# A change to a kernel

A Trainium2 kernel in Tile for eight cores. Each change is traced through the code before it is run; then its result is given, and at the end why.

## The inputs

From the reference program:

~~~python
D_MODEL = 1024
BATCH = 1
SEQ = 512
DEPTH = 2
N_A_LAYERS = DEPTH // 2
N_B_LAYERS = DEPTH - N_A_LAYERS
GDN_HEADS = 8
GDN_DK = 128
GDN_DV = 128
D_QK = GDN_HEADS * GDN_DK
D_VA = GDN_HEADS * GDN_DV
GDN_CONV_CH = 2 * D_QK + D_VA
GDN_IN = 2 * D_QK + 2 * D_VA + 2 * GDN_HEADS
CONV_WIDTH = 4
CHUNK = 64
MLA_HEADS = 8
Q_LORA = 512
KV_LORA = 256
D_NOPE = 128
D_ROPE = 64
D_V = 128
ROPE_THETA = 10000.0
Q_BLOCK = 128
N_EXPERTS = 64
TOP_K = 8
N_GROUPS = 8
TOPK_GROUPS = 4
D_EXPERT = 256
D_SHARED = 256
ROUTED_SCALE = 2.5
EXPERT_BLOCK = 128
DN_ALPHA = (2 * DEPTH) ** 0.25
DN_BETA = (8 * DEPTH) ** -0.25
EPS = 1e-6
LN_EPS = 1e-5
F32 = jnp.float32
kernel_name = 'yoco_gdn_mla_moe_deepnorm'
~~~

The reference program's inputs, by name, type and shape, before any split over the cores:

~~~text
x: bfloat16 [1, 512, 1024]
a_w_in: bfloat16 [1, 1024, 4112]
a_conv_w: bfloat16 [1, 4, 3072]
a_A_log: bfloat16 [1, 8]
a_dt_bias: bfloat16 [1, 8]
a_onorm_w: bfloat16 [1, 128]
a_w_out: bfloat16 [1, 1024, 1024]
b_w_dq: bfloat16 [1, 1024, 512]
b_qnorm_w: bfloat16 [1, 512]
b_w_uq: bfloat16 [1, 512, 1536]
b_w_o: bfloat16 [1, 1024, 1024]
kv_w_dkv: bfloat16 [1024, 320]
kv_norm_w: bfloat16 [256]
kv_w_ukv: bfloat16 [256, 2048]
ln1_g: bfloat16 [2, 1024]
ln1_b: bfloat16 [2, 1024]
ln2_g: bfloat16 [2, 1024]
ln2_b: bfloat16 [2, 1024]
moe_w_router: bfloat16 [2, 1024, 64]
moe_router_bias: bfloat16 [2, 64]
moe_w_gate: bfloat16 [2, 64, 1024, 256]
moe_w_up: bfloat16 [2, 64, 1024, 256]
moe_w_down: bfloat16 [2, 64, 256, 1024]
moe_ws_gate: bfloat16 [2, 1024, 256]
moe_ws_up: bfloat16 [2, 1024, 256]
moe_ws_down: bfloat16 [2, 256, 1024]
~~~

## The kernel

This version passes the check below. Parts that the changes do not touch are left out, as marked.

~~~python
import ml_dtypes
import numpy as np
from concourse import mybir
import concourse.bass as bass
from concourse.kernels.custom_comms.mesh import (
    tile_mesh_allgather_device,
    tile_mesh_alltoall_device,
)
AXES = ("core_a", "core_b", "hbm")
GROUPS = [list(range(8))]
DT = mybir.dt
BF, F16, F32 = DT.bfloat16, DT.float16, DT.float32
Alu = mybir.AluOpType
AF = mybir.ActivationFunctionType
AX = mybir.AxisListType
ALPHA = 4.0 ** 0.25
EPS = 1e-6
LN_EPS = 1e-5
NEG = -1e30
NBUF = 6
CAPS = (96, 112)
AHEAD = ({0: ((5, "u"), (5, "d")), 1: ((6, "g"), (6, "u")), 2: ((6, "d"),), 3: ((7, "g"),), 4: ((7, "u"),)},
         {0: ((5, "u"), (5, "d")), 2: ((6, "g"), (6, "u")), 3: ((6, "d"),), 4: ((7, "g"),), 5: ((7, "u"),)})
def input_shard_spec():
    return {
        "a_A_log": (None, AXES),
        "a_dt_bias": (None, AXES),
        "b_w_uq": (None, None, AXES),
        "kv_w_ukv": (None, AXES),
        "moe_w_gate": (None, AXES, None, None),
        "moe_w_up": (None, AXES, None, None),
        "moe_w_down": (None, AXES, None, None),
    }
def _mask_pack():
    p = np.arange(128)
    j, i = p[:, None], p[None, :]
    m_eq = np.where(i >= j, 0.0, NEG)
    m_el = np.where(i > j, 0.0, NEG)
    m_ca = np.where(i <= j, 0.0, NEG)
    lv = []
    for l in range(7):
        b = 1 << l
        lv.append(-((j // (2 * b) == i // (2 * b)) & ((j // b) % 2 == 0) & ((i // b) % 2 == 1)).astype(np.float32))
    return np.concatenate([m_ca, m_eq, m_el] + lv, 1).astype(ml_dtypes.bfloat16)
def _sel_pack():
    p = np.arange(24)
    sel = [np.repeat((p % 8 == n)[:, None].astype(np.float32), 128, 1) for n in range(8)]
    return np.concatenate(sel + [-t for t in sel[4:]], 1).astype(ml_dtypes.bfloat16)
def _parity_pack():
    p, r = np.arange(128)[:, None], np.arange(8)[None, :]
    return np.where(p // 64 == r % 2, 2.5, 0.0).astype(np.float32)
def _rope_pack():
    inv = 1.0 / (10000.0 ** (np.arange(0, 64, 2, dtype=np.float32) / 64))
    ang = (np.arange(512, dtype=np.float32)[:, None] * inv[None, :]).astype(np.float32)
    cos, sin = np.cos(ang).T, np.sin(ang).T
    return np.concatenate([cos, cos, -sin, sin], 0).astype(np.float32)
def kernel(tc, ins, outs):
    nc = tc.nc
    V, S, G, T, D = nc.vector, nc.scalar, nc.gpsimd, nc.tensor, nc.sync
    pid_d = nc.sync.partition_id()
    pid_v = nc.vector.partition_id()
    pid_g = nc.gpsimd.partition_id()
    def bc(ap, shape):
        return ap.to_broadcast(shape)
    def wview(t):
        return t.rearrange("(k p) c -> p k c", p=128)
    with tc.sbuf_pool(name="main", bufs=1) as pool, tc.psum_pool(name="ps", bufs=4) as psum:
        uid = [0]
        SYNC = mybir.DependencyInfo(mybir.DependencyClass.Sync, mybir.DependencyReason.DATA)
        def load(out, in_, after=None, **kw):
            i = D.dma_start(out=out, in_=in_, **kw)
            if after is not None:
                tc.add_manual_dep(i.ins, after.ins.name, SYNC, reason="keep bulk loads off the exchanges")
            return i
        def sb(shape, dt, name):
            return pool.tile(shape, dt, name=name)
        one_tag = [False]
        def ps(shape=(128, 512), dt=F32, tag=None):
            uid[0] += 1
            tag = tag or ("ps" if one_tag[0] else ("ps", "pp", "pq", "pp")[uid[0] % 4])
            return psum.tile(list(shape), dt, name="ps%d" % uid[0], tag=tag, bufs=4 if tag == "pp" else 2)
        def warm(n, after=None, rhs=None):
            w = ps(tag="pp")
            for i in range(n):
                mm = T.matmul(w[:], lhsT=id_bf[:], rhs=lvm[:, 0:4, :] if rhs is None else rhs, start=True, stop=True)
                if i == 0 and after is not None:
                    tc.add_manual_dep(mm.ins, after.ins.name, SYNC, reason="PE clock")
        S.preload_act_table_set("natural_log_exp_and_others")
        x_tok = pool.tile([128, 4, 1024], BF, name="x_tok", tag="xa")
# ... lines 90 to 93 left out
        wq = pool.tile([128, 8, 4, 128], BF, name="w_in_qkvz", tag="yr")
        def load_w(n):
            D.dma_start(out=wq[:, :, n, :], in_=w_in[:, :, bass.ds(pid_d * 128 + n * 1024, 128)])
# ... lines 97 to 123 left out
        w_out = pool.tile([128, 8, 1024], BF, name="w_out", tag="wo")
        D.dma_start(out=w_out[:], in_=wview(ins["a_w_out"][0]))
        lnrow = sb([70, 128], BF, "lnrow")
        for n, nm in enumerate(["ln1_g", "ln1_b", "ln2_g", "ln2_b"]):
# ... lines 128 to 131 left out
        def load_shared(l, after=None):
            o = moe_w[l]
            o["router"] = pool.tile([128, 8, 64], BF, name="w_router%d" % l, tag="router")
            load(o["router"][:], wview(ins["moe_w_router"][l]), after)
            o["rbias"] = pool.tile([128, 64], BF, name="rbias%d" % l)
            load(o["rbias"][:], ins["moe_router_bias"][l:l + 1, :].to_broadcast([128, 64]), after)
            o["sg"] = pool.tile([128, 8, 256], BF, name="sg%d" % l, tag="sg")
            o["su"] = pool.tile([128, 8, 256], BF, name="su%d" % l, tag="su")
            o["sd"] = pool.tile([128, 2, 1024], BF, name="sd%d" % l, tag="sd")
# ... lines 141 to 144 left out
        def load_gu(l, e, after=None, after_u=None):
            gu = pool.tile([128, 8, 512], BF, name="gu%d_%d" % (e, l), tag="wgu", bufs=NBUF)
            load(gu[:, :, 0:256], wview(ins["moe_w_gate"][l, e]), after)
            load(gu[:, :, 256:512], wview(ins["moe_w_up"][l, e]), after_u or after)
            moe_w[l]["gu", e] = gu
        def load_part(l, part, after=None):
            e, w = part
            if w == "d":
                load_wd(l, e, after)
                return
            if w == "g":
                moe_w[l]["gu", e] = pool.tile([128, 8, 512], BF, name="gu%d_%d" % (e, l), tag="wgu", bufs=NBUF)
            gu = moe_w[l]["gu", e]
            if w == "g":
                load(gu[:, :, 0:256], wview(ins["moe_w_gate"][l, e]), after)
            else:
                load(gu[:, :, 256:512], wview(ins["moe_w_up"][l, e]), after)
        def load_wd(l, e, after=None):
            wd = pool.tile([128, 2, 1024], BF, name="wd%d_%d" % (e, l), tag="wd", bufs=NBUF)
            load(wd[:], wview(ins["moe_w_down"][l, e]), after)
            moe_w[l]["d", e] = wd
        def load_experts(l, es, after=None):
            for e in es:
                load_gu(l, e, after)
                load_wd(l, e, after)
# ... lines 170 to 220 left out
        xds = [nc.dram_tensor("xdram%d" % l, [512, 1024], F16) for l in range(2)]
        ydram = [nc.dram_tensor("ydram%s" % t, [640, 1024], F16) for t in "ab"]
# ... lines 223 to 230 left out
        def zero_fill(after):
            for t in range(2):
                for a in range(1, 5):
                    load(ydram[t][a * 128:(a + 1) * 128, :], zer[:], after)
        stage = [tc.sbuf_pool(name="gdn", bufs=1)]
        cur = [stage[0].__enter__()]
        def sb(shape, dt, name):
            return cur[0].tile(shape, dt, name=name)
        def next_stage(nm):
            stage[0].__exit__(None, None, None)
            stage[0] = tc.sbuf_pool(name=nm, bufs=1)
            cur[0] = stage[0].__enter__()
        man = tc.manual_schedule(engines={mybir.EngineType.Activation, mybir.EngineType.PE, mybir.EngineType.DVE})
        man.__enter__()
# ... lines 245 to 251 left out
        def proj_mm(n, p, ks):
            for k in ks:
                T.matmul(p[:], lhsT=wq[:, k, n, :], rhs=xT[:, k, :], start=(k == 0), stop=(k == 7))
        def conv_in(n, p):
            pr = cur[0].tile([128, 516], F16, name="proj%d" % n, tag="proj", bufs=2)
            G.memset(pr[:, 0:3], 0.0)
            V.tensor_copy(pr[:, 3:515], p[:])
            return pr
        def conv(n, pr, tag=None, p2=None, ws=range(4)):
            p2 = p2 or ps(tag=tag)
            for w in ws:
                T.matmul(p2[:], lhsT=diag[:, n, w, :], rhs=pr[:, w:w + 512], start=(w == 0), stop=(w == 3))
            return p2
        def act_silu(n, p2):
            o = sb([128, 512], F16, "qkv%d" % n)
            S.activation(o[:], p2[:], AF.Silu)
            return o
# ... lines 269 to 323 left out
        sqk = cur[0].tile([128, 512], BF, name="sqk", tag="sq")
# ... lines 325 to 327 left out
        CLR, CKD, CGL, CB = 0, 1, 2, 3
# ... lines 329 to 334 left out
        pEL, pEQ, pRQ = ps(), ps(), ps()
        mbc = lambda n: bc(msk_bf[:, n:n + 1, :], [128, 4, 128])
        T.matmul(pEL[:], lhsT=id_bf[:], rhs=mbc(1), start=True, stop=False)
        for c in range(4):
# ... lines 339 to 351 left out
        rn = cur[0].tile([128, 2, 512], F32, name="rn")
# ... lines 353 to 357 left out
        EL = sb([128, 512], F16, "EL")
        EQ = sb([128, 512], F16, "EQ")
        RQ = sb([128, 512], F16, "RQ")
# ... lines 361 to 367 left out
        LT = sb([128, 4, 128], F16, "LT")
# ... lines 369 to 373 left out
        ltall = pool.tile([128, 7, 4, 128], F16, name="ltall", tag="xa")
        lts = []
        def level_mask(l, eng):
            t = ltall[:, l]
            eng.tensor_tensor(t, LT[:], bc(lvm[:, l:l + 1, :], [128, 4, 128]), op=Alu.mult)
            lts.append(t)
        level_mask(0, V)
# ... lines 381 to 389 left out
        def snap(dst, src, l, q, nm, eng):
            t = cur[0].tile([128, 2, 128], F16, name="%s_%d_%d" % (nm, l, q), tag="%s%d" % (nm, q), bufs=2)
            (S.copy if eng is S else eng.tensor_copy)(t[:], src[:])
            dst[q] = t
        for q, h_ in enumerate(halves):
# ... lines 395 to 402 left out
        def z_part(c):
            for k in range(8):
                T.matmul(hold("z", [128, 4, 128])[:, c, :], lhsT=xT[:, k, c * 128:(c + 1) * 128], rhs=wq[:, k, 3, :],
                         start=(k == 0), stop=(k == 7))
        def fill(l, end):
            if l in (2, 4):
                z_part(l - 2 + end)
                if (l, end) == (4, 1):
                    T.matmul(hold("nq")[:], lhsT=one_bf[:], rhs=sqq[:], start=True, stop=True)
            elif l == 3 and end == 0:
                held["vc"] = conv(2, pr2, tag="pq", ws=(0, 1))
            elif l == 3:
# ... lines 415 to 449 left out
        sqq = cur[0].tile([128, 512], BF, name="sqq", tag="sq")
# ... lines 451 to 453 left out
        def hold(nm, shape=(128, 512), dt=F32):
            if nm not in held:
                held[nm] = ps(shape, dt, tag="pq")
            return held[nm]
# ... lines 458 to 460 left out
        kw = pool.tile([128, 4, 128], F16, name="kw", tag="hhi", bufs=2)
        kd = pool.tile([128, 4, 128], F16, name="kd", tag="hhi", bufs=2)
        vb = pool.tile([128, 4, 128], F16, name="vb", tag="hlo", bufs=2)
        attnT = pool.tile([128, 512], F16, name="attnT", tag="hlo", bufs=2)
        eb = lambda n: bc(ecol[:, n, :].unsqueeze(2), [128, 4, 128])
        for l in range(1, 7):
            M1 = [None, None]
            for q in range(2):
                pm = ps([128, 2, 128], tag="ps")
                for i in range(2):
                    T.matmul(pm[:, i, :], lhsT=lts[l][:, q * 2 + i, :], rhs=Tm[q][:, i, :], start=True, stop=True)
                snap(M1, pm, l, q, "M1", S if q and l not in (2, 5) else V)
            fill(l, 0)
            if l in (2, 6):
                side_work(2 if l == 2 else 5)
            for q in range(2):
# ... lines 477 to 483 left out
                if l < 6:
                    snap(Tm, pT_[q], l, q, "Tm", S if l not in (1, 5) else V)
                snap(A, pA[q], l, q, "Am", V if (q == 0 or l < 6) else S)
            fill(l, 1)
            if l not in (2, 5):
                side_work(l)
        one_tag[0] = False
        plr = ps([128, 70], BF)
        T.transpose(plr[:], lnrow[:], id_bf[0:70, 0:70])
        lnpq = pool.tile([128, 70], F32, name="lnpq")
        V.tensor_copy(lnpq[:], plr[:])
        hT = pool.tile([128, 8, 64], F32, name="hT_x", tag="h", bufs=2)
# ... lines 496 to 508 left out
        vn0 = cur[0].tile([128, 128], F16, name="vn0", tag="vn", bufs=2)
        V.tensor_copy(vn0[:], pu[:, 0, :])
        V.tensor_copy(u[:, 1:4, :], pu[:, 1:4, :])
        ogT = pool.tile([128, 512], F16, name="ogT", tag="oT")
# ... lines 513 to 517 left out
        def put_og(c):
            pT = ps([128, 128], F16)
            T.transpose(pT[:], og[:, c, :], id_h[:])
            return S.copy(ogT[:, c * 128:(c + 1) * 128], pT[:])
        pos = []
        def mul_og(c):
            V.scalar_tensor_tensor(og[:, c, :], pos[c][:], rstd[:, c:c + 1], zs[:, c, :], op0=Alu.mult, op1=Alu.mult)
        for c in range(4):
            cs = slice(c * 128, (c + 1) * 128)
            vn = vn0 if c == 0 else cur[0].tile([128, 128], F16, name="vn%d" % c, tag="vn", bufs=2)
# ... lines 528 to 538 left out
            if c < 3:
                S16n = cur[0].tile([128, 128], F16, name="S16_%d" % c, tag="S16_", bufs=2)
                S32n = cur[0].tile([128, 128], F32, name="S32_%d" % c, tag="S32_", bufs=2)
# ... lines 542 to 548 left out
                        put_og(c - 2)
                    V.scalar_tensor_tensor(S32n[:], S32[:], ecol[:, CGL, c:c + 1], pS[:], op0=Alu.mult, op1=Alu.add)
                S16, S32 = S16n, S32n
            else:
                mul_og(2)
                put_og(1)
            S.activation(sq_j[:], po[:], AF.Square, accum_out=ssq[:, c:c + 1])
            S.activation(rstd[:, c:c + 1], ssq[:, c:c + 1], AF.Ln, scale=1.0 / 128, bias=epsc[:, 0:1])
            S.activation(rstd[:, c:c + 1], rstd[:, c:c + 1], AF.Exp, scale=-0.5)
            pos.append(po)
            warm(2 if c == 3 else 1)
        mul_og(3)
        put_og(2)
        warm(1)
        got_a = put_og(3)
        warm(4)
        def exchange_heads(oT, nm):
            rec = pool.tile([128, 8, 64], F16, name="rec_" + nm, tag="rec")
            tile_mesh_alltoall_device(tc, rec[:], oT[:].rearrange("p (s t) -> p s t", s=8), "R p S t -> S p R t",
                                      replica_groups=GROUPS)
            return rec
        def out_proj(rec, w):
            p = ps([128, 8, 64])
            for d in range(8):
                for h in range(8):
                    T.matmul(p[:, d, :], lhsT=w[:, h, d * 128:(d + 1) * 128], rhs=rec[:, h, :],
                             start=(h == 0), stop=(h == 7))
            return p
        def layer_norm(h_prev, p, which, l, nm):
            yh = [cur[0].tile([128, 4, 64], F32, name="y32%d%s" % (q, nm), tag="yh%d" % q) for q in range(2)]
            y16 = [cur[0].tile([128, 4, 64], F16, name="y16%d%s" % (q, nm), tag="y16%d" % q) for q in range(2)]
            ysq = cur[0].tile([128, 8, 64], BF, name="ysq" + nm, tag="ysq")
            st = ps([128, 2, 64])
            for q in range(2):
                hs = slice(q * 4, q * 4 + 4)
                V.scalar_tensor_tensor(yh[q][:], h_prev[:, hs, :], ALPHA, p[:, hs, :], op0=Alu.mult, op1=Alu.add)
                S.activation(ysq[:, hs, :], yh[q][:], AF.Square)
                (V if q else G).tensor_copy(y16[q][:], yh[q][:])
            for d in range(8):
                T.matmul(st[:, 0, :], lhsT=mean_h[:], rhs=y16[d // 4][:, d % 4, :], start=(d == 0), stop=(d == 7))
            for d in range(8):
                T.matmul(st[:, 1, :], lhsT=mean_bf[:], rhs=ysq[:, d, :], start=(d == 0), stop=(d == 7))
            warm(6 if l and which == 0 else 9)
            mu = st[:, 0, :]
            m2 = sb([128, 64], F32, "m2" + nm)
            S.activation(m2[:], mu, AF.Square)
            var = sb([128, 64], F32, "var" + nm)
            rs = sb([128, 64], F32, "rs" + nm)
            hb = [sb([128, 4, 64], BF, "hb%d" % q) for q in range(2)] if which and l else None
            h = pool.tile([128, 8, 64], F32, name="h" + nm, tag="h", bufs=2)
            hi = pool.tile([128, 8, 64], F16, name="hhi" + nm, tag="hhi", bufs=2)
            lo = pool.tile([128, 8, 64], F16, name="hlo" + nm, tag="hlo", bufs=2)
            halves = (slice(0, 4), slice(4, 8))
            b3 = lambda t: bc(t.unsqueeze(1), [128, 4, 64])
            w3 = lambda n, hs: bc(lnp[:, n, l, hs].unsqueeze(2), [128, 4, 64])
            for q in (1, 0):
                V.tensor_tensor(yh[q][:], yh[q][:], b3(mu), op=Alu.subtract)
                if q == 1:
                    V.tensor_tensor(var[:], st[:, 1, :], m2[:], op=Alu.subtract)
            S.activation(rs[:], var[:], AF.Ln, bias=epsc[:, 1:2])
            S.activation(rs[:], rs[:], AF.Exp, scale=-0.5)
            if which == 0:
                S.preload_act_table_set("sigmoid_and_others")
            for q, hs in enumerate(halves):
                (G if q else V).tensor_tensor(yh[q][:], yh[q][:], w3(2 * which, hs), op=Alu.mult)
            for q in range(2):
                V.tensor_tensor(yh[q][:], yh[q][:], b3(rs[:]), op=Alu.mult)
            if which and l:
                for q, hs in enumerate(halves):
                    V.tensor_tensor(hb[q][:], yh[q][:], w3(2 * which + 1, hs), op=Alu.add)
                return hb, None, None
            for q, hs in enumerate(halves):
                V.tensor_tensor(h[:, hs, :], yh[q][:], w3(2 * which + 1, hs), op=Alu.add)
                S.copy(hi[:, hs, :], h[:, hs, :])
            for hs in halves:
                V.tensor_tensor(lo[:, hs, :], h[:, hs, :], hi[:, hs, :], op=Alu.subtract)
            return h, hi, lo
        def moe(l, h, hi, lo):
            W = moe_w[l]
            nm = "m%d" % l
            CAP = CAPS[l]
            MAXP = -(-512 // CAP)
            got_x, idx_i, hu_i = [], [], []
            pxs = [ps([64, 4, 128], F16) for _ in range(2)]
            for d in range(8):
                T.transpose(pxs[d // 4][:, d % 4, :], hi[:, d, :], id_h[:])
            xs = sb([64, 1024], F16, "xs" + nm)
            for q in range(2):
                (V.tensor_copy if q else S.copy)(xs[:, q * 512:(q + 1) * 512], pxs[q][:].rearrange("p a b -> p (a b)"))
            xdram = xds[l]
            grec = sb([128, 8, 8], F16, "grec" + nm)
            block = tc.collective(replica_groups=GROUPS, shared_outs=[xdram[:, :], grec[:]], sems=2)
            cc = block.__enter__()
            x_inc = cc.remote_dma_broadcast_einops(xdram[:, :], xs[:], remote_sem=cc.sems[0],
                                                   repeat="R p f -> S (R p) f")
            pl = ps([128, 64])
            for half in range(2):
                n = 0
                for src in (hi, lo):
                    for d in range(8):
                        T.matmul(pl[half * 64:half * 64 + 64, :], lhsT=src[:, d, :], rhs=W["router"][:, d, :],
                                 start=(n == 0), stop=(n == 15), tile_position=(0, half * 64))
                        n += 1
            sc = sb([128, 64], F32, "sc" + nm)
            S.activation(sc[:], pl[:], AF.Sigmoid)
            S.preload_act_table_set("silu_and_others")
            bi = sb([128, 64], F32, "bi" + nm)
            V.tensor_tensor(bi[:], sc[:], W["rbias"][:], op=Alu.add)
            m8 = sb([128, 8, 8], F32, "m8" + nm)
            for g in range(8):
                V.max(m8[:, g, :], bi[:, g * 8:(g + 1) * 8])
            gs = sb([128, 8], F32, "gs" + nm)
            V.tensor_tensor(gs[:], m8[:, :, 0], m8[:, :, 1], op=Alu.add)
            gm = sb([128, 8], F32, "gm" + nm)
            V.max(gm[:], gs[:])
            gk = sb([128, 8], F32, "gk" + nm)
            V.tensor_scalar(gk[:], gs[:], gm[:, 3:4], 1.0, op0=Alu.is_ge, op1=Alu.subtract)
            mb = sb([128, 8, 8], F32, "mb" + nm)
            V.scalar_tensor_tensor(mb[:], bc(gk[:].unsqueeze(2), [128, 8, 8]), 1e30, bi[:].rearrange("p (g e) -> p g e", g=8),
                                   op0=Alu.mult, op1=Alu.add)
            t8 = sb([128, 8], F32, "t8" + nm)
            V.max(t8[:], mb[:].rearrange("p g e -> p (g e)"))
            wt = sb([128, 64], F32, "wt" + nm)
            ws = sb([128, 1], F32, "ws" + nm)
            V.scalar_tensor_tensor(wt[:], mb[:].rearrange("p g e -> p (g e)"), t8[:, 7:8], sc[:], op0=Alu.is_ge, op1=Alu.mult,
                                   accum_out=ws[:])
            V.tensor_scalar(ws[:], ws[:], 1e-20, None, op0=Alu.add)
            V.reciprocal(ws[:], ws[:])
            gate = sb([128, 64], F16, "gate" + nm)
            got_w = V.tensor_scalar(gate[:], wt[:], ws[:, 0:1], parc[:, 0:1], op0=Alu.mult, op1=Alu.mult)
            g_inc = cc.remote_dma_broadcast_einops(grec[:], gate[:].rearrange("p (s e) -> p s e", s=8),
                                                   remote_sem=cc.sems[1], rearrange="R p S e -> S p R e")
            cc.wait_inc(cc.sems[0], x_inc, acquire=[xdram[:, :]])
            cc.wait_inc(cc.sems[1], g_inc, acquire=[grec[:]])
            block.__exit__(None, None, None)
            pgu = ps([128, 4, 64])
            for m in range(4):
                w = W["sg"] if m < 2 else W["su"]
                for d in range(8):
                    T.matmul(pgu[:, m, :], lhsT=w[:, d, (m % 2) * 128:(m % 2 + 1) * 128], rhs=hi[:, d, :],
                             start=(d == 0), stop=(d == 7))
            sgl = sb([128, 2, 64], F32, "sgl" + nm)
            S.activation(sgl[:], pgu[:, 0:2, :], AF.Silu)
            hs = sb([128, 2, 64], F16, "hs" + nm)
            sul = sb([128, 2, 64], F32, "sul" + nm)
            S.copy(sul[:], pgu[:, 2:4, :])
            G.tensor_tensor(hs[:], sgl[:], sul[:], op=Alu.mult)
            psh = ps([128, 8, 64])
            for d in range(8):
                for m in range(2):
                    T.matmul(psh[:, d, :], lhsT=W["sd"][:, m, d * 128:(d + 1) * 128], rhs=hs[:, m, :],
                             start=(m == 0), stop=(m == 1))
            warm(2)
            res = sb([128, 8, 64], F32, "res" + nm)
            S.activation(res[:], psh[:], AF.Copy, scale=1.0 / ALPHA)
            G.tensor_tensor(res[:], res[:], h[:], op=Alu.add)
            if l:
                G.tensor_tensor(res[:], res[:], ysum[:], op=Alu.subtract)
            if l:
                slu = [[sb([128, 2, CAP], F16, "slu%d%d" % (i, j)) for j in range(2)] for i in range(2)]
                for t in slu[0] + slu[1]:
                    G.memset(t[:], 0.0)
            tg = sb([128, 4, 8, 2], F16, "tg" + nm)
            G.tensor_copy(tg[:, :, :, 0], bc(tokid[:].unsqueeze(2), [128, 4, 8]))
            g4 = grec[:].rearrange("p (c two) e -> p c two e", two=2)
            sel2 = sb([128, 8, 8], F16, "sel2" + nm)
            V.tensor_scalar(sel2[:], grec[:], 0.0, None, op0=Alu.is_gt)
            s4 = sel2[:].rearrange("p (c two) e -> p c two e", two=2)
            got_g = V.tensor_tensor(tg[:, :, :, 1], g4[:, :, 0, :], g4[:, :, 1, :], op=Alu.add)
            load_part(l, (3, "d"), got_w)
            load_part(l, (4, "g"), got_g)
            sel = sb([128, 4, 8], F16, "sel" + nm)
            V.tensor_scalar(sel[:], tg[:, :, :, 1], 0.0, None, op0=Alu.is_gt)
            ppos = ps([128, 4, 8])
            for t in range(2):
                T.matmul(ppos[:], lhsT=tri_h[:], rhs=s4[:, :, t, :], start=(t == 0), stop=False)
            for c in range(3):
                for t in range(2):
                    T.matmul(ppos[:, c + 1:4, :], lhsT=one_h[:], rhs=bc(s4[:, c:c + 1, t, :], [128, 3 - c, 8]),
                             start=False, stop=(c == 2 and t == 1))
            warm(2)
            posm = sb([128, 4, 8], F32, "posm" + nm)
            V.scalar_tensor_tensor(posm[:], ppos[:], 1.0, sel[:], op0=Alu.add, op1=Alu.mult)
            idx = sb([128, 8], DT.int32, "idx" + nm)
            idg = sb([128, 8], DT.int32, "idg" + nm)
            wsl = sb([128, 8], F32, "wsl" + nm)
            pixs = [ps([128, 8, 2]) for _ in range(2)]
            Xg = []
            Pm = {}
            def gather(ix, suffix):
                xg = cur[0].tile([CAP, 1024], F16, name="xg%s%s" % (suffix, nm), tag="xg", bufs=6 if l else 7)
                G.indirect_dma_start(out=xg[:], out_offset=None, in_=xdram[:, :],
                                     in_offset=bass.IndirectOffsetOnAxis(ap=ix, axis=0))
                return xg
            def slots(px, ig, ix, ws_):
                V.tensor_scalar(ig, px[:, 0:1], -128.0, 0.0, op0=Alu.add, op1=Alu.max)
                V.tensor_scalar(ix, px[:, 0:1], prow[0:CAP, 0:1], None, op0=Alu.max)
                return V.tensor_copy(ws_, px[:, 1:2])
            def look_p(e):
                Pm[e] = cur[0].tile([128, 4, CAP], F16, name="P%d%s" % (e, nm), tag="P", bufs=2)
                for c in range(4):
                    V.tensor_scalar(Pm[e][:, c, :], iota1[:, 0:CAP], posm[:, c, e:e + 1], None, op0=Alu.is_equal)
            def look_m(e):
                for c in range(4):
                    T.matmul(pixs[e % 2][0:CAP, e, :], lhsT=Pm[e][:, c, :], rhs=tg[:, c, e, :], start=(c == 0), stop=(c == 3))
            def look_i(e):
                idx_i.append(slots(pixs[e % 2][0:CAP, e, :], idg[0:CAP, e:e + 1], idx[0:CAP, e:e + 1], wsl[0:CAP, e:e + 1]))
                Xg.append(gather(idg[0:CAP, e:e + 1], "%d" % e))
            man_moe = tc.manual_schedule(engines={mybir.EngineType.PE, mybir.EngineType.DVE, mybir.EngineType.Pool})
            man_moe.__enter__()
            pcnt = ps([128, 8])
            for e in range(5):
                look_p(e)
                look_m(e)
                if e == 0:
                    for c in range(4):
                        T.matmul(pcnt[0:1, :], lhsT=one_h[:, 0:1], rhs=sel[:, c, :], start=(c == 0), stop=(c == 3))
                else:
                    if e < 4:
                        warm(2)
                    look_i(e - 1)
                if e == 2:
                    load_part(l, (4, "u"), idx_i[-1])
                    ncl = counts[l]
                    V.tensor_scalar(ncl[:], pcnt[0:1, :], 1.0, float(CAP), op0=Alu.max, op1=Alu.min)
                    npass = sb([1, 9], F32, "npass" + nm)
                    V.tensor_scalar(npass[:, 0:8], pcnt[0:1, :], float(CAP), None, op0=Alu.is_gt)
            yrec = pool.tile([128, 8, 1024], F16, name="yrec" + nm, tag="xa")
            def send():
                with tc.collective(replica_groups=GROUPS, shared_outs=[yrec[0:64], yrec[64:128]], sems=1) as cc:
                    n = 0
                    for t in range(2):
                        n += cc.remote_dma_broadcast_einops(yrec[t * 64:t * 64 + 64], ydram[t][128:640, :], remote_sem=cc.sems[0],
                                                            rearrange="R (S p) f -> S p R f")
                        if t == 0:
                            tc.add_manual_dep(cc.last_trigger.ins, pause.ins.name, SYNC, reason="last rows first")
                    cc.wait_inc(cc.sems[0], n, acquire=[yrec[0:64], yrec[64:128]])
            def dyn(ap, e, eng=T):
                return ap.shape_from_register(eng.shape_register(e))
            def ex_regs(e):
                for eng in (T, S):
                    n_e = eng.value_load(ncl[0:1, e:e + 1], min_val=1, max_val=CAP)
                    eng.move_shape([eng.shape_register(e)], [[(1, n_e)] if eng is T else [(1, n_e), (CAP, 2)]])
            def ex_in(xg, sfx):
                xt = [cur[0].tile([128, 4, CAP], BF if l else F16, name="xt%s%d%s" % (sfx, i, nm), tag="xt%d" % i, bufs=2)
                      for i in range(2)]
                for half in range(2):
                    p = ps([128, 4, CAP], F16)
                    for d in range(4):
                        c0 = (half * 4 + d) * 128
                        got_x.append(T.transpose(p[:, d, :], xg[:, c0:c0 + 128], id_h[0:CAP, 0:CAP]))
                    (S.copy if half else V.tensor_copy)(xt[half][:], p[:])
                return xt
            def ex_gu(e, gu, xt, sfx):
                p = ps([128, 4, CAP])
                cut = (lambda ap, eng=T: dyn(ap, e, eng)) if l and e is not None else (lambda ap, eng=T: ap)
                for m in range(4):
                    for d in range(8):
                        T.matmul(cut(p[:, m, :]), lhsT=gu[:, d, m * 128:(m + 1) * 128],
                                 rhs=cut(xt[d // 4][:, d % 4, :]), start=(d == 0), stop=(d == 7))
                if l and e is not None:
                    g, u = slu[e % 2]
                    S.activation(cut(g[:], S), cut(p[:, 0:2, :], S), AF.Silu)
                    S.activation(cut(u[:], S), cut(p[:, 2:4, :], S), AF.Copy)
                    return g[:], u[:]
                g = cur[0].tile([128, 2, CAP], F32, name="sl%s%s" % (sfx, nm), tag="sl", bufs=2)
                S.activation(g[:], p[:, 0:2, :], AF.Silu)
                return g[:], p[:, 2:4, :]
            def ex_hu(g, u, sfx):
                t = cur[0].tile([128, 2, CAP], F16, name="hu%s%s" % (sfx, nm), tag="hu", bufs=2)
                hu_i.append(V.tensor_tensor(t[:], g, u, op=Alu.mult))
                return t
            def ex_dn(hu, wd, ix, ws_, table, sfx):
                Y = cur[0].tile([CAP, 1024], F16, name="Y%s%s" % (sfx, nm), tag="Y", bufs=4)
                for hh in range(2):
                    p = ps()
                    for m in range(2):
                        T.matmul(p[0:CAP, :], lhsT=hu[:, m, :], rhs=wd[:, m, hh * 512:(hh + 1) * 512],
                                 start=(m == 0), stop=(m == 1))
                    if hh:
                        done = S.activation(Y[:, 512:1024], p[0:CAP, :], AF.Copy, scale=ws_)
                    else:
                        V.tensor_scalar(Y[:, 0:512], p[0:CAP, :], ws_, None, op0=Alu.mult)
                return done, G.indirect_dma_start(out=ydram[table][:, :], in_=Y[:], in_offset=None, compute_op=Alu.add,
                                                  out_offset=bass.IndirectOffsetOnAxis(ap=ix, axis=0))
            def ex_out(e):
                return ex_dn(hu[e], W["d", e], idx[0:CAP, e:e + 1], wsl[0:CAP, e:e + 1], e % 2, "%d" % e)
            xt, hu = {}, {}
            xt[0] = ex_in(Xg[0], "0")
            for part in ((4, "d"), (5, "g")):
                load_part(l, part, got_x[0])
            if l:
                ex_regs(0)
            warm(1)
            look_i(4)
            for e in range(8):
                if e < 3:
                    look_p(5 + e)
                gu_ps = ex_gu(e, W["gu", e], xt[e], "%d" % e)
                if e < 3:
                    look_m(5 + e)
                if e + 1 < 8:
                    xt[e + 1] = ex_in(Xg[e + 1], "%d" % (e + 1))
                hu[e] = ex_hu(*gu_ps, "%d" % e)
                if e < 3:
                    look_i(5 + e)
                for part in AHEAD[l].get(e, ()):
                    load_part(l, part, hu_i[-1] if l and e else got_x[-1])
                if e > 0:
                    out_i = ex_out(e - 1)[0]
                if e == 5:
                    load_part(l, (7, "d"), out_i if l else hu_i[-1])
                if l and e + 1 < 8:
                    ex_regs(e + 1)
            last = ex_out(7)
            pause = G.memset(zer[:, 0:512], 0.0)
            man_moe.__exit__(None, None, None)
            pcnt = ps([128, 8])
            for c in range(4):
                T.matmul(pcnt[0:1, :], lhsT=one_h[:, 0:1], rhs=sel[:, c, :], start=(c == 0), stop=(c == 3))
            for k in range(2, MAXP):
                V.scalar_tensor_tensor(npass[:, 0:8], pcnt[0:1, :], float(CAP * k), npass[:, 0:8],
                                       op0=Alu.is_gt, op1=Alu.add)
            V.reduce_max(npass[:, 8:9], npass[:, 0:8], axis=AX.X)
            npi = sb([1, 9], DT.int32, "npi" + nm)
            V.tensor_copy(npi[:], npass[:])
            most = nc.values_load(npi[0:1, 8:9], min_val=0, max_val=MAXP - 1)
            with tc.If(most > 0):
                with tc.For_i(0, 8, 1) as ev:
                    n_e = nc.values_load(npi[0:1, bass.ds(ev, 1)], min_val=0, max_val=MAXP - 1)
                    with tc.For_i(0, n_e, 1):
                        pv = posm[:, :, bass.ds(ev, 1)]
                        V.tensor_scalar(pv, pv, -float(CAP), None, op0=Alu.add)
                        posf = cur[0].tile([128, 4], F32, name="posf" + nm, tag="posf")
                        V.tensor_copy(posf[:].unsqueeze(2), pv)
                        tgf = cur[0].tile([128, 4, 2], F16, name="tgf" + nm, tag="tgf")
                        V.tensor_copy(tgf[:].unsqueeze(2), tg[:, :, bass.ds(ev, 1), :])
                        guf = pool.tile([128, 8, 512], BF, name="guf_%d" % l, tag="yr")
                        wdf = pool.tile([128, 2, 1024], BF, name="wdf_%d" % l, tag="rec2")
                        for nmw, dst in (("moe_w_gate", guf[:, :, 0:256]), ("moe_w_up", guf[:, :, 256:512]), ("moe_w_down", wdf[:])):
                            load(dst, ins[nmw][l, bass.ds(ev, 1)].rearrange("o (k p) c -> p (o k) c", p=128))
                        Pf = cur[0].tile([128, 4, CAP], F16, name="Pf" + nm, tag="P", bufs=2)
                        for c in range(4):
                            V.tensor_scalar(Pf[:, c, :], iota1[:, 0:CAP], posf[:, c:c + 1], None, op0=Alu.is_equal)
                        pixf = ps([128, 2])
                        for c in range(4):
                            T.matmul(pixf[0:CAP, :], lhsT=Pf[:, c, :], rhs=tgf[:, c, :], start=(c == 0), stop=(c == 3))
                        idgf = cur[0].tile([CAP, 1], DT.int32, name="idgf" + nm, tag="idgf")
                        idxf = cur[0].tile([CAP, 1], DT.int32, name="idxf" + nm, tag="idxf")
                        wsf = cur[0].tile([CAP, 1], F32, name="wslf" + nm, tag="wslf")
                        slots(pixf[0:CAP, :], idgf[:], idxf[:], wsf[:])
                        xf = ex_in(gather(idgf[:], "f"), "f")
                        ex_dn(ex_hu(*ex_gu(None, guf, xf, "f"), "f"), wdf, idxf[:], wsf[:], 1, "f")
            S.preload_act_table_set("natural_log_exp_and_others")
            if l == 0:
                load_latent(last[1])
                load_experts(1, range(1), last[1])
                load_shared(1, last[1])
            warm(15, last[1])
            send()
            pr = ps([128, 8, 64])
            for d in range(8):
                for r in range(8):
                    T.matmul(pr[:, d, :], lhsT=yrec[:, r, d * 128:(d + 1) * 128], rhs=id2h[:],
                             start=(r == 0), stop=(r == 7))
            return res, pr
        ysum = pool.tile([128, 8, 64], F32, name="ysum")
        lat_w = []
        def load_latent(after):
            w_dqkv = pool.tile([128, 8, 832], BF, name="w_dqkv", tag="wo")
            load(w_dqkv[:, :, 0:512], wview(ins["b_w_dq"][0]), after)
            load(w_dqkv[:, :, 512:832], wview(ins["kv_w_dkv"]), after)
            lat_w.append(w_dqkv)
        def ln_after_moe(l, h, hi, lo, nm):
            res, pr = moe(l, h, hi, lo)
            out = layer_norm(res, pr, 1, l, nm)
            if l == 0:
                S.activation(ysum[:], pr[:], AF.Copy, scale=1.0 / ALPHA)
            return out
        rec0 = exchange_heads(ogT, "a")
        next_stage("moe0")
        p0 = out_proj(rec0, w_out)
        zero_fill(got_a)
        load_part(0, (3, "u"), got_a)
        h1, h1h, h1l = layer_norm(hT, p0, 0, 0, "a")
        h2, h2h, h2l = ln_after_moe(0, h1, h1h, h1l, "b")
        next_stage("mla")
        man.__exit__(None, None, None)
        man = tc.manual_schedule(engines={mybir.EngineType.Activation, mybir.EngineType.PE, mybir.EngineType.DVE})
        man.__enter__()
        w_dq, w_dkv = lat_w[0][:, :, 0:512], lat_w[0][:, :, 512:832]
        lat = [sb([128, 7, 64], F16, "lat%d" % i) for i in range(2)]
        rloc = sb([128, 64], F32, "rloc")
        G.tensor_copy(rloc[:], rope[:, bass.ds(pid_g * 64, 64)])
        wsw = sb([128, 4, 128], BF, "wsw")
        G.tensor_copy(wsw[:, :, 0:64], w_uq[:, :, 128:192])
        G.tensor_copy(wsw[:, :, 64:96], w_uq[:, :, 160:192])
        G.tensor_copy(wsw[:, :, 96:128], w_uq[:, :, 128:160])
        wkr = sb([128, 8, 128], BF, "wkr")
        G.tensor_copy(wkr[:, :, 0:64], w_dkv[:, :, 256:320])
        G.tensor_copy(wkr[:, :, 64:96], w_dkv[:, :, 288:320])
        G.tensor_copy(wkr[:, :, 96:128], w_dkv[:, :, 256:288])
        pc = ps([128, 6, 64], tag="pp")
        pkr = ps([128, 64], tag="ps")
        for m in range(6):
            for si, src in enumerate((h2h, h2l)):
                for d in range(8):
                    lw = w_dq[:, d, m * 128:(m + 1) * 128] if m < 4 else w_dkv[:, d, (m - 4) * 128:(m - 3) * 128]
                    T.matmul(pc[:, m, :], lhsT=lw, rhs=src[:, d, :], start=(si == 0 and d == 0), stop=(si == 1 and d == 7))
        for n, (si, d) in enumerate((si, d) for si in range(2) for d in range(8)):
            T.matmul(pkr[:], lhsT=wkr[:, d, :], rhs=(h2h, h2l)[si][:, d, :], start=(n == 0), stop=(n == 15))
        lsq = sb([128, 6, 64], BF, "lsq")
        S.activation(lsq[:], pc[:], AF.Square)
        pst = ps([128, 2, 64], tag="pq")
        for m in range(4):
            T.matmul(pst[:, 0, :], lhsT=half_bf[:], rhs=lsq[:, m, :], start=(m == 0), stop=(m == 3))
        for m in range(2):
            T.matmul(pst[:, 1, :], lhsT=one_bf[:], rhs=lsq[:, 4 + m, :], start=(m == 0), stop=(m == 1))
        krm = sb([128, 64], F32, "krm")
        V.tensor_tensor(krm[:], pkr[:], rloc[:], op=Alu.mult)
        lc = sb([128, 6, 64], F32, "lc")
        V.tensor_tensor(lc[:], pc[:], bc(qn.unsqueeze(2), [128, 6, 64]), op=Alu.mult)
        pkd = ps([128, 64], tag="ps")
        T.matmul(pkd[:], lhsT=dupf[:], rhs=krm[:], start=True, stop=True)
        warm(4)
        lrs = sb([128, 2, 64], F32, "lrs")
        S.activation(lrs[:], pst[:], AF.Ln, scale=1.0 / 256, bias=epsc[:, 0:1])
        S.activation(lrs[:], lrs[:], AF.Exp, scale=-0.5)
        S.copy(lat[0][:, 6, :], pkd[:])
        for dst in (lat[0], lc):
            V.tensor_tensor(dst[:, 0:4, :], lc[:, 0:4, :], bc(lrs[:, 0:1, :], [128, 4, 64]), op=Alu.mult)
            V.tensor_tensor(dst[:, 4:6, :], lc[:, 4:6, :], bc(lrs[:, 1:2, :], [128, 2, 64]), op=Alu.mult)
        V.tensor_tensor(lat[1][:, 6, :], pkd[:], lat[0][:, 6, :], op=Alu.subtract)
        lall = [pool.tile([128, 8, 7, 64], F16, name="lall%d" % i, tag=("xa", "yr")[i]) for i in range(2)]
        warm(4, V.tensor_tensor(lat[1][:, 0:6, :], lc[:], lat[0][:, 0:6, :], op=Alu.subtract))
        with tc.collective(replica_groups=GROUPS, shared_outs=[lall[0][:], lall[1][:]], sems=2) as cc:
            incs = [cc.remote_dma_broadcast_einops(lall[i][:], lat[i][:], remote_sem=cc.sems[i],
                                                   repeat="R p k t -> S p R k t") for i in range(2)]
            for i in range(2):
                cc.wait_inc(cc.sems[i], incs[i], acquire=[lall[i][:]])
        blocks = (3, 2, 1, 0)
        pkn, pq, pqr = (ps(tag="pp") for _ in range(3))
        pvv = ps([128, 4, 128], tag="pp")
        sc_ps = {i: ps(tag="pq" if i % 2 else "ps") for i in blocks}
        for i in blocks:
            T.matmul(sc_ps[i][:, 0:(i + 1) * 128], lhsT=id_bf[:], rhs=caus[:, (3 - i) * 128:512], start=True, stop=False)
        got_lat = None
        for part in range(2):
            la = lall[part]
            for k in range(4):
                i_ = T.matmul(pqr[:], lhsT=wsw[:, k, :], rhs=la[:, :, k, :], start=(part + k == 0), stop=(part + k == 4))
                got_lat = got_lat or i_
            for k in range(2):
                T.matmul(pkn[:], lhsT=w_ukv[:, k, 0:128], rhs=la[:, :, 4 + k, :], start=(part + k == 0), stop=(part + k == 2))
            for k in range(4):
                T.matmul(pq[:], lhsT=w_uq[:, k, 0:128], rhs=la[:, :, k, :], start=(part + k == 0), stop=(part + k == 4))
        w_o = pool.tile([128, 8, 1024], BF, name="w_o", tag="wo")
        load(w_o[:], wview(ins["b_w_o"][0]), got_lat)
        load(moe_w[1]["sd"][:], wview(ins["moe_ws_down"][1]), got_lat)
        load_gu(1, 1, got_lat)
        qh = [[sb([128, 512], F16, "qh%d%d" % (a, b)) for b in range(2)] for a in range(2)]
        kh = [sb([128, 512], F16, "kh%d" % b) for b in range(2)]
        qr32 = sb([128, 512], F32, "qr32")
        SCALE = 192.0 ** -0.5
        V.scalar_tensor_tensor(qr32[:], pqr[:], SCALE, rope[:], op0=Alu.mult, op1=Alu.mult)
        S.copy(qh[1][0][:], qr32[:])
        V.tensor_copy(kh[0][:], pkn[:])
        V.tensor_tensor(qh[1][1][:], qr32[:], qh[1][0][:], op=Alu.subtract)
        S.activation(qh[0][0][:], pq[:], AF.Copy, scale=SCALE)
        V.tensor_tensor(kh[1][:], pkn[:], kh[0][:], op=Alu.subtract)
        V.scalar_tensor_tensor(qh[0][1][:], pq[:], SCALE, qh[0][0][:], op0=Alu.mult, op1=Alu.subtract)
        khr = lambda part, b, nk: kh[b][:, 0:nk] if part == 0 else lall[b][:, 0:nk // 64, 6, :]
        oT = pool.tile([128, 512], F16, name="oT", tag="oT")
        mxs, pes, sms, pns = {}, {}, {}, {}
        for part in (1, 0):
            for i in blocks:
                nk = (i + 1) * 128
                qs = slice(i * 128, (i + 1) * 128)
                for n, (a, b) in enumerate(((0, 0), (0, 1), (1, 0))):
                    T.matmul(sc_ps[i][:, 0:nk], lhsT=qh[part][a][:, qs], rhs=khr(part, b, nk), start=False,
                             stop=(part == 0 and n == 2))
        for r in range(8):
            po = 64 * (r % 2)
# ... lines 1032 to 1035 left out
        def soft_m(i):
            mxs[i] = sb([128, 1], F32, "mx%d" % i)
            V.reduce_max(mxs[i][:], sc_ps[i][:, 0:(i + 1) * 128], axis=AX.X, negate=True)
        def soft_e(i):
            nk = (i + 1) * 128
            pes[i] = cur[0].tile([128, 512], F32, name="pe%d" % i, tag="pe", bufs=2)
            sms[i] = sb([128, 2], F32, "sm%d" % i)
            S.activation(pes[i][:, 0:nk], sc_ps[i][:, 0:nk], AF.Exp, bias=mxs[i][:], accum_out=sms[i][:, 0:1])
        def soft_n(i):
            nk = (i + 1) * 128
            V.reciprocal(sms[i][:, 1:2], sms[i][:, 0:1])
            pns[i] = cur[0].tile([128, 512], F16, name="pn%d" % i, tag="pn", bufs=2)
            V.tensor_scalar(pns[i][:, 0:nk], pes[i][:, 0:nk], sms[i][:, 1:2], None, op0=Alu.mult)
        def soft_b(i):
            pt = ps([128, 4, 128], F16, tag="pp")
            for c in range(i + 1):
                T.transpose(pt[:, c, :], pns[i][:, c * 128:(c + 1) * 128], id_h[:])
            pTs = cur[0].tile([128, 4, 128], F16, name="pTs%d" % i, tag="pTs", bufs=2)
            S.copy(pTs[:, 0:i + 1, :], pt[:, 0:i + 1, :])
            pns[i] = pTs
        def soft_c(i):
            po = ps([128, 128], tag="pp")
            for c in range(i + 1):
                T.matmul(po[:], lhsT=vtk[:, c, :], rhs=pns[i][:, c, :], start=(c == 0), stop=(c == i))
            return V.tensor_copy(oT[:, i * 128:(i + 1) * 128], po[:])
# ... lines 1061 to 1090 left out
        of = [pool.tile([64, 512], BF, name="of%d" % q, tag="hhi", bufs=2) for q in range(2)]
        oall = [pool.tile([64, 8, 512], BF, name="oall%d" % q, tag=("xa", "yr")[q]) for q in range(2)]
# ... lines 1093 to 1108 left out
~~~

## The check

Each version is built for the chip and then run in the instruction-level simulator with its race detector on. The run must end, and the outputs must be finite and agree with the reference within bounds. A version can fail by a data race, a semaphore race, a deadlock, NaN or inf, wrong values, a read of memory that it has not written, or a refusal by the build. The simulator fills memory that was never written with NaN and refuses most reads of bytes that still belong to an earlier tile. Tile gives a tile its slot at its first write; tiles of one tag take their slots in the order in which the code first writes them, while other ready work may be reordered; a deadlock over slots is found when the kernel is built.

## Change 1, to the kernel above

~~~diff
--- before.py
+++ after.py
@@ -704,7 +704,7 @@
             G.tensor_tensor(res[:], res[:], h[:], op=Alu.add)
             if l:
                 G.tensor_tensor(res[:], res[:], ysum[:], op=Alu.subtract)
-            if l:
+            if True:
                 slu = [[sb([128, 2, CAP], F16, "slu%d%d" % (i, j)) for j in range(2)] for i in range(2)]
                 for t in slu[0] + slu[1]:
                     G.memset(t[:], 0.0)
@@ -790,7 +790,7 @@
                     n_e = eng.value_load(ncl[0:1, e:e + 1], min_val=1, max_val=CAP)
                     eng.move_shape([eng.shape_register(e)], [[(1, n_e)] if eng is T else [(1, n_e), (CAP, 2)]])
             def ex_in(xg, sfx):
-                xt = [cur[0].tile([128, 4, CAP], BF if l else F16, name="xt%s%d%s" % (sfx, i, nm), tag="xt%d" % i, bufs=2)
+                xt = [cur[0].tile([128, 4, CAP], BF, name="xt%s%d%s" % (sfx, i, nm), tag="xt%d" % i, bufs=2)
                       for i in range(2)]
                 for half in range(2):
                     p = ps([128, 4, CAP], F16)
@@ -801,12 +801,12 @@
                 return xt
             def ex_gu(e, gu, xt, sfx):
                 p = ps([128, 4, CAP])
-                cut = (lambda ap, eng=T: dyn(ap, e, eng)) if l and e is not None else (lambda ap, eng=T: ap)
+                cut = (lambda ap, eng=T: dyn(ap, e, eng)) if e is not None else (lambda ap, eng=T: ap)
                 for m in range(4):
                     for d in range(8):
                         T.matmul(cut(p[:, m, :]), lhsT=gu[:, d, m * 128:(m + 1) * 128],
                                  rhs=cut(xt[d // 4][:, d % 4, :]), start=(d == 0), stop=(d == 7))
-                if l and e is not None:
+                if e is not None:
                     g, u = slu[e % 2]
                     S.activation(cut(g[:], S), cut(p[:, 0:2, :], S), AF.Silu)
                     S.activation(cut(u[:], S), cut(p[:, 2:4, :], S), AF.Copy)
@@ -837,8 +837,7 @@
             xt[0] = ex_in(Xg[0], "0")
             for part in ((4, "d"), (5, "g")):
                 load_part(l, part, got_x[0])
-            if l:
-                ex_regs(0)
+            ex_regs(0)
             warm(1)
             look_i(4)
             for e in range(8):
@@ -858,7 +857,7 @@
                     out_i = ex_out(e - 1)[0]
                 if e == 5:
                     load_part(l, (7, "d"), out_i if l else hu_i[-1])
-                if l and e + 1 < 8:
+                if e + 1 < 8:
                     ex_regs(e + 1)
             last = ex_out(7)
             pause = G.memset(zer[:, 0:512], 0.0)
~~~

### Trace

1. The diff, hunk by hunk.
 - `if True:` allocates four `slu` tiles `[128, 2, CAP]` F16 in layer 0 as well, each zeroed by `G.memset`. CAP is 96 there.
 - `xt` becomes BF for both layers. Tags `xt0`/`xt1` and bufs=2 stay. Element size stays 2 bytes.
 - `cut` becomes dynamic in layer 0 for every expert with a number; `e is None` stays static.
 - The branch writing `slu` by two ACT instructions is taken in layer 0. Tag `sl` remains for the overflow path only.
 - `ex_regs(0)` and `ex_regs(e + 1)` run in layer 0, with value loads and shape registers on PE and ACT.

2. Space. Each `slu` tile holds 2·96·2 = 384 bytes per partition, so the four add 1536 bytes to stage `moe0`. `xt` stays 4·96·2 = 768 bytes a tile. Several allocations of the main pool are left out, so no total can be formed; the growth is small. The names `slu00` to `slu11` now occur in `moe0` and again in the later stage's pool. These are separate pools entered through `next_stage`; whether the builder minds a repeated name is not shown.

3. Who writes the count that `ex_regs` reads? `ncl = counts[l]` and `V.tensor_scalar(ncl[:], pcnt[0:1, :], 1.0, float(CAP), op0=Alu.max, op1=Alu.min)` stand at `e == 2` of the look-up loop without a test on `l`. Layer 0 therefore writes its own counts before `ex_regs(0)`. The allocation of `counts` is left out, but the unguarded write already uses index 0. `pcnt` comes from four matmuls over 128 tokens each, at `e == 0`. Values lie in 1..96, matching `min_val=1, max_val=CAP`.

4. Shapes. For PE, `[(1, n_e)]` replaces the free dims of `p[:, m, :]` and `xt[..][:, d % 4, :]`: n_e contiguous columns on both. For ACT, `[(1, n_e), (CAP, 2)]` covers `p[:, 0:2, :]` and `g[:]`, innermost first, with step 96 between the two blocks. Both tiles have rows of 96 elements, so 96 elements is the right step in F32 PSUM and in F16 SBUF. `p` takes 4·96·4 = 1536 bytes, inside one 2048-byte bank.

5. Does anything read columns that the shortened instructions never wrote? Take n_e = 60 at e = 0. PE writes columns 0..59 of each m block, and ACT reads only 0..59 of them, so unwritten PSUM is not read. `ex_hu` multiplies all 96 columns of `g` and `u`: columns 60..95 hold the zeros of `G.memset(t[:], 0.0)`. At e = 2, with n_e = 50, the same pair `slu[0]` has columns 50..59 left from expert 0, finite, and zeros beyond. The last trip, e = 7, uses `slu[1]` after experts 1, 3 and 5. `ex_dn` scales each row by `ws_`; an empty slot has no one in its column of `Pm`, so its weight sums to 0 and its row is finite times 0. No NaN arises here.

6. Where do those empty rows land? `slots` gives `ix = max(px, prow)`, with px = 0 for an empty slot. The value of `prow` is left out; this expression is unaltered, and Y is still zero for those rows. The scatter is therefore unaffected by the cut.

7. Hazards on `slu`. ACT writes pair 0 at e = 0, DVE reads it in `ex_hu(0)`, and ACT rewrites it at e = 2. These are tracked tile accesses, and the DVE read precedes the second write in code. The Pool memset precedes the first ACT write, again tracked. `ex_hu` used to read `p[:, 2:4, :]` from PSUM; it now reads SBUF only, so the bank of `p` is released after the ACT copy.

8. Could the new order cycle? Per trip, PE runs `ex_gu(e)`, `look_m`, `ex_in(e+1)`, `ex_out(e-1)`, then the register load. ACT runs Silu(e), Copy(e), the half copy for `xt[e+1]`, the half of Y for e-1, then its load of count e+1. DVE runs the other half copy, then `ex_hu(e)`, then its half of Y. Each waits on earlier items of the others: `ex_out(e-1)` needs `hu[e-1]`, finished in the preceding trip. Register e+1 is set at the end of trip e, before `ex_gu(e+1)` uses it, on the same engine. Counts depend on no expert result. No cycle appears. At e = 7 the guard `e + 1 < 8` stops the last load.

9. Registers in layer 1. Each engine sets shape registers 0..7 again from `counts[1]` before using them. The overflow loop passes `None`, hence uses none of them and keeps the full static width; its `sl` write and PSUM operand are as before. `slu` is not touched there.

10. Operand rules. `hu` is a DVE multiply of two F16 SBUF tiles at the same partitions. ACT reads PSUM F32 and writes SBUF F16. The `xt` copies go from F16 PSUM to BF SBUF on DVE and ACT, reads that the Trainium skill's PSUM page allows for any dtype. The matmuls become BF by BF. No low-precision PSUM write is added.

11. Numbers. What does BF for `xt` lose in layer 0? `hi` and `xs` are F16 with 11 significant bits; BF keeps 8. Each expert input now has relative rounding up to 2^-9 instead of at most 2^-12 carried from F16. Summed over 1024 inputs, gate and up products each carry about 1e-3 relative error, and the routed output somewhat more, well above the F16 rounding of `hu` and Y. The extra F16 rounding of `g` and `u` adds about 2^-12 and is minor.

12. Where does that error go? Layer 0's output passes `layer_norm(res, pr, 1, 0, "b")`, and h2 is kept as `hi` plus `lo`. Downstream the code protects precision in several places: `lat[0]`/`lat[1]`, `qh` and `kh` as pairs, and the router run over `(hi, lo)`. All of this serves layer 1's attention scores and its discrete choice: `op0=Alu.is_ge` against `t8[:, 7:8]` and `gm[:, 3:4]`. Layer 1's own `xt` in BF comes after the last routing, so its error is only smooth. In layer 0 the same rounding comes before a top-8 of 64 for 512 tokens. Near ties between eighth and ninth scores can then flip, exchanging an expert of weight near 2.5/8 for that token.

13. Is a flip certain? The score gaps and the bounds depend on data not printed. The routed part is added to `h * ALPHA` and normalised, which dilutes the error to perhaps a few 1e-4 in h2. That is comparable to other F16 roundings, though larger than those on this path. The suspicion stays open as the strongest one.

14. Forecast. Counts, shapes, stale columns, ordering and operand kinds close by the lines quoted. The riskiest new access is the full-width read of `slu` in `ex_hu`, closed by the memset. What remains is the layer 0 precision drop ahead of layer 1's routing; wrong finite values are the likeliest failure, with a pass nearly as plausible.

Verdict before the run: it gives wrong values (chance of passing: 45 in 100).

### Result

The version passed the check.

## Why change 1 passed

A near version read memory that it had not written, or went out of bounds:

~~~text
concourse.bass_interp.WorkerFailure: Worker process crashed during simulation: 1 (exit code 1), 2 (exit code 1), 3 (exit code 1), 4 (exit code 1), 5 (exit code 1)
Worker 1 raised RuntimeError: Attempt to read data for sbuf tensor ysum_842 (id: 152) accessed memory that's uninitialized
(The other workers' errors are in this exception's `raised`, and on stderr.)
~~~

From that version to this one:

~~~diff
--- before.py
+++ after.py
@@ -703,5 +703,5 @@
             S.activation(res[:], psh[:], AF.Copy, scale=1.0 / ALPHA)
             G.tensor_tensor(res[:], res[:], h[:], op=Alu.add)
-            if True:
+            if l:
                 G.tensor_tensor(res[:], res[:], ysum[:], op=Alu.subtract)
             if True:
~~~

The change widens layer 1's expert path to layer 0. It could break most easily where an instruction uses bytes layer 0 had never produced.

Inside the expert path, `ex_hu` multiplies all 96 columns of `g` and `u`, while `cut(g[:], S)` and `cut(u[:], S)` write only n_e of them. `G.memset(t[:], 0.0)`, now under `if True:`, writes the rest first. The counts for `ex_regs` come from `V.tensor_scalar(ncl[:], pcnt[0:1, :], ...)`, which has no test on `l`.

Just above stands a second `if l:`, around `G.tensor_tensor(res[:], res[:], ysum[:], op=Alu.subtract)`. It must stay. The only printed writer of `ysum` is `S.activation(ysum[:], pr[:], AF.Copy, scale=1.0 / ALPHA)` in `ln_after_moe`, reached after `moe(0, ...)` returns. The near version made this guard `if True:`, so layer 0 subtracted a tile nobody had written; the message names `ysum_842` as uninitialized. In layer 1 the write has happened.

The deciding rule, that a read needs an earlier write, comes from the check and the message; the code gives the order. BF `xt` in layer 0 stayed within the check's bounds.

On a chip. No chip run of this version is shown, and a pass in the simulator leaves that open.

The trace in hindsight. Steps 11 to 13 misled the forecast. Step 12 assumed that BF rounding in layer 0's experts could flip "a top-8 of 64" by enough to fail; neither score gaps nor bounds were known. The printed code showed that expert weights were already BF (`gu` and `wd` tiles) and that `h * ALPHA`, the shared expert and the router inputs `hi`, `lo` bypass `xt`. That confines the extra rounding of `xt` to the routed experts' inputs; it does not measure the error against the check's bounds and did not prove a pass.

Step 11's bounds are also each too small by a factor of two: with round to nearest, 11 significant bits give F16 a bound of 2^-11 per rounding, not 2^-12, and 8 give BF 2^-8, not 2^-9. Step 3 says four matmuls over 128 tokens each fill `pcnt`, which agrees with the code, and step 5's memset argument holds.

No step visited the `if l:` left around the `ysum` subtraction, two lines above the changed one. Which guards stay was the real risk. The trace named no second fault beyond the rounding.

To carry over. When a path guarded by layer is opened to the first layer, check for each neighbouring guard whether its tiles have a writer before that layer, and whether full-width readers of shortened writes see initialised columns.
